# A change to a kernel

A Trainium2 kernel in raw Bass. Each change is traced through the code before it is run; then its result is given, and at the end why.

## The inputs

From the reference program:

~~~python
D_MODEL = 1024
BATCH = 1
SEQ = 256
DEPTH = 2
DEC_BATCH = 8
DEC_SEQ = 4
PAST_LEN = 2048
PAGE_SIZE = 128
N_BRANCH = 4
BRANCH_WIDTH = D_MODEL // N_BRANCH
EPS = 1e-6
GLA_HEADS = 4
GLA_HEAD_K = BRANCH_WIDTH // GLA_HEADS // 2
GLA_HEAD_V = BRANCH_WIDTH // GLA_HEADS
GLA_GATE_RANK = 16
GLA_GATE_TAU = 16.0
GLA_CHUNK = 32
MLA_HEADS = 4
MLA_NOPE_DIM = 64
MLA_ROPE_DIM = 32
MLA_V_DIM = BRANCH_WIDTH // MLA_HEADS
MLA_Q_LORA = 256
MLA_KV_LORA = 128
ROPE_THETA = 10000.0
Q_BLOCK = 128
RWKV_HEADS = 4
RWKV_HEAD = BRANCH_WIDTH // RWKV_HEADS
RWKV_DECAY_LORA = 64
RWKV_A_LORA = 64
RWKV_GATE_LORA = 128
RWKV_LN_EPS = 64e-5
MLSTM_HEADS = 4
MLSTM_HEAD_QK = BRANCH_WIDTH // MLSTM_HEADS
MLSTM_HEAD_V = BRANCH_WIDTH // MLSTM_HEADS
MLSTM_CHUNK = 64
MEM_LEN = 256
CA_HEADS = 4
CA_HEAD_DIM = D_MODEL // CA_HEADS
D_FF = 2816
CONV_W = 3
GLA_SIZES = (GLA_HEADS * GLA_HEAD_K, GLA_HEADS * GLA_HEAD_K, GLA_HEADS * GLA_HEAD_V, GLA_GATE_RANK, GLA_HEADS * GLA_HEAD_V)
~~~

The reference program's inputs, by name, type and shape:

~~~text
x_prompt: float32 [1, 256, 1024]
x_sample: float32 [8, 4, 1024]
mem_prompt: float32 [1, 256, 1024]
cache_ckv: float32 [2, 160, 128, 128]
cache_kpe: float32 [2, 160, 128, 32]
page_table: int32 [8, 16]
cache_mem_k: float32 [2, 8, 256, 4, 256]
cache_mem_v: float32 [2, 8, 256, 4, 256]
state_gla: float32 [2, 8, 4, 32, 64]
state_rwkv: float32 [2, 8, 4, 64, 64]
state_rwkv_shift: float32 [2, 8, 1024]
state_mlstm_c: float32 [2, 8, 4, 64, 64]
state_mlstm_n: float32 [2, 8, 4, 64]
state_mlstm_m: float32 [2, 8, 4]
state_conv: float32 [2, 8, 2, 2816]
norm_pre_mix: float32 [2, 1024]
norm_post_mix: float32 [2, 1024]
norm_pre_ca: float32 [2, 1024]
norm_post_ca: float32 [2, 1024]
norm_pre_ffn: float32 [2, 1024]
norm_post_ffn: float32 [2, 1024]
w_in: float32 [2, 1024, 7352]
gla_w_gate2: float32 [2, 16, 128]
gla_b_gate: float32 [2, 128]
gla_norm: float32 [2, 64]
mla_norm_q: float32 [2, 256]
mla_norm_kv: float32 [2, 128]
mla_w_uq: float32 [2, 256, 384]
mla_w_uk: float32 [2, 4, 128, 64]
mla_w_uv: float32 [2, 4, 128, 64]
rwkv_mu: float32 [2, 1024]
rwkv_w0: float32 [2, 256]
rwkv_w2: float32 [2, 64, 256]
rwkv_a0: float32 [2, 256]
rwkv_a2: float32 [2, 64, 256]
rwkv_g2: float32 [2, 128, 256]
rwkv_k_k: float32 [2, 256]
rwkv_k_a: float32 [2, 256]
rwkv_r_k: float32 [2, 4, 64]
rwkv_ln_w: float32 [2, 256]
rwkv_ln_b: float32 [2, 256]
mlstm_i_bias: float32 [2, 4]
mlstm_f_bias: float32 [2, 4]
mlstm_norm: float32 [2, 256]
w_branch: float32 [2, 4, 256, 1024]
w_out: float32 [2, 1024, 1024]
ca_norm_mem: float32 [2, 1024]
ca_w_q: float32 [2, 1024, 1024]
ca_w_k: float32 [2, 1024, 1024]
ca_w_v: float32 [2, 1024, 1024]
ca_w_o: float32 [2, 1024, 1024]
ffn_w_up: float32 [2, 1024, 5632]
ffn_conv_w: float32 [2, 3, 2816]
ffn_conv_b: float32 [2, 2816]
ffn_w_down: float32 [2, 2816, 1024]
~~~

## The kernel

This version passes the check below. Parts that the changes do not touch are left out, as marked.

~~~python
from contextlib import ExitStack
import numpy as np
import concourse.bass as bass
from concourse import mybir
F32 = mybir.dt.float32
I32 = mybir.dt.int32
ALU = mybir.AluOpType
ACT = mybir.ActivationFunctionType
AX = mybir.AxisListType
P = 128
D = 1024
KD = D // P
L = 2
TP, NB, TS = 256, 8, 4
NS = NB * TS
N = TP + NS
PAGES, PAGE = 16, 128
MEM_SLOTS = 7
POOL = NB * PAGES * 5 // 4
KEYS = PAGES * PAGE
# ... lines 21 to 23 left out
CH = 64
NCH = TP // CH
TT = [(0, 128), (128, 128), (256, NS)]
# ... lines 27 to 53 left out
    CON[_name] = _v
    _v += _n
NCON = _v
# ... lines 57 to 64 stand in the diff
MIXING = [("gate", *MIX[0]), ("gate", *MIX[1])]
for _k, _dn in enumerate(MIX):
    MIXING += [("up", *_dn)] + [("gate", *_m) for _m in (MIX[_k + 2:_k + 3] if _k < 4 else MIX[_k + 2:_k + 5] if _k == 4
# ... lines 68 to 73 left out
IN_FIRST = len(IN_ORDER)
IN_ORDER += [j for j in range(NF) if j not in IN_ORDER and j != SPARE]
def plan():
    tiles, at = [], 0
    def add(stage, index, n, reader, hold=False):
        nonlocal at
        tiles.append((stage, index, at, n, reader))
        if not hold:
            at += n
    for j in IN_ORDER[:IN_FIRST]:
        add("in", j, KD, "dve" if j in IN_ORDER[:EARLY] else "act")
    for i in range(3):
        add("in_tok", i, 4 * KD, "act", hold=i < 2)
    for j in IN_ORDER[IN_FIRST:]:
        add("late", j, KD, "act")
    at += (-at) % SLOT
    for stage, d, n in MIXING:
        add(stage, (d, n), *((KD, "act") if stage == "gate" else (2, "dve")))
    for j in range(KD):
        add("mem_k", j, KD, "act")
    for stage in ("mem_v0", "out", "mem_v1", "ca_q", "ca_o"):
        if stage in ("mem_v0", "mem_v1"):
            add(stage, 0, 4 * KD, "act", hold=True)
            add(stage, 1, 4 * KD, "act")
        else:
            for j in range(KD):
                add(stage, j, KD, "dve" if stage == "ca_q" and j < EARLY else "act")
    for stage, j in FFN:
        add(stage, j, KD, "act" if stage == "ffn_a" and j >= 2 else "dve")
    for j in range(KD):
        add("down", j, KF, "act")
# ... lines 105 to 108 left out
TILES, NBLOCK = plan()
NSLOT = -(-NBLOCK // SLOT)
# ... lines 111 to 121 left out
BANK = [bank_of(g) for g in range(len(TILES))]
# ... lines 123 to 125 left out
N_IN = next(t[2] for t in TILES if t[0] == "gate") // SLOT
assert N_IN % RING == 3
def gate_read(d, n):
    return READ_NO[next(g for g, t in tiles_of("gate") if t[1] == (d, n))]
def block_done(end):
    return max(g + 1 for g, t in enumerate(TILES) if t[2] < end)
def slot_done(s):
    return block_done((s + 1) * SLOT)
STAGES = {
# ... lines 135 to 147 left out
    "mla_tensor": ("mla_ss", "mla_q", "mla_ql", "mla_own", "mla_o"),
# ... lines 149 to 159 left out
TIMES = {series: {"norm_squares": KD, "norm_applied": KD, "norm_gained": KD, "norm_early": KD - 1}.get(series, 1)
         for series in STAGES}
PLACE = {stage: k * TIMES[series] for series, stages in STAGES.items() for k, stage in enumerate(stages)}
EACH = {series: len(stages) * TIMES[series] for series, stages in STAGES.items()}
for _n, _names in (
        (1, "halo first_scaled ca_ot"),
        (5, "gate_made"),
        (2, "ca_max ca_o ca_oc ca_p ca_pn ca_pt ca_ptc ca_s conv_halo mla_max mla_ol mla_olc mla_p mla_pn mla_pt mla_ptc mla_s"),
# ... lines 168 to 172 left out
        (8, "ca_o_s ca_ss_s mixed mla_pv page_scores"),
# ... lines 174 to 179 left out
        (64, "stores"),
        (80, "stores_ml")):
    EACH.update(dict.fromkeys(_names.split(), _n))
# ... lines 183 to 189 stand in the diff
            return ctx.enter_context(nc.sbuf_tensor(name, shape, dt))
        sems = {}
        def S(name):
            name = SERIES.get(name, name)
            if name not in sems:
                sems[name] = ctx.enter_context(nc.semaphore(name))
            return sems[name]
        now = [0]
        def at(name, n=1):
            return S(name), n + PLACE.get(name, 0) + now[0] * EACH[SERIES.get(name, name)]
        def before(name, n=1):
            return S(name), n + PLACE.get(name, 0) + (now[0] - 1) * EACH[SERIES.get(name, name)]
        ring = sb("weight_ring", [P, RING, SLOT * P])
# ... lines 203 to 205 left out
        pages = sb("pages", [1, NB * PAGES], I32)
# ... lines 207 to 215 left out
        WORK = 18208
        L_WORK = 8640
        work = sb("work", [P, WORK])
        ps = ctx.enter_context(nc.psum_tensor("banks", [P, 8, 512], F32))
        def carve(word, *shape):
            n = int(np.prod(shape))
            assert word + n <= WORK, (word, n)
            a = work[:, word:word + n]
            if len(shape) == 2:
                a = a.rearrange("p (a b) -> p a b", a=shape[0])
            elif len(shape) == 3:
                a = a.rearrange("p (a b c) -> p a b c", a=shape[0], b=shape[1])
            return a, word + n
        def C(name, n=None, rows=P, r0=0):
            n = {"ident": P, "ones": P}.get(name, 1) if n is None else n
# ... lines 231 to 234 left out
            return mat[r0:r1, MAT[name] + a:MAT[name] + b]
        ident = C("ident")
        eps, eps_r, one = C("eps"), C("eps_r"), C("one")
# ... lines 238 to 256 stand in the diff
        g_cum, w0 = carve(w0, N)
        g_eb, w0 = carve(w0, N)
        g_enb, w0 = carve(w0, N)
# ... lines 260 to 265 left out
        g_vb = sqf[:, 0:4 * NB * 64].rearrange("p (h n) -> p h n", h=4)
# ... lines 267 to 269 left out
        g_s1, _ = carve(g0, NB, 64)
        m_cqn, w0 = carve(g0, 2, N)
# ... lines 272 to 280 left out
        m_qz, w0 = carve(w0, NB // 2, 96)
        m_qpz, w0 = carve(w0, NB // 2, 288)
        m_sq, _ = carve(w0, 3, N)
        m_ol, w0 = carve(w0, 4, N)
# ... lines 285 to 291 stand in the diff
        m_own = sqf[:, 1024:1024 + P]
        m_po = sqf[:, 1152:1152 + NS]
        m_selr = sqf[:, 1184:1216]
        m_sums = sqf[:, 1216:1218]
        m_recs = sqf[:, 1218:1219]
        m_tops = sqf[0:1, 1220:1220 + NS]
        m_row = sqf[0:1, 1252:1252 + P]
        m_pot = sqf[0:NS, 1380:1380 + P]
        m_os = sqf[:, 1508:1764]
# ... lines 301 to 343 left out
        r_d = work[:, w0 - 5 * 2 * N:w0 - 5 * 2 * N + 8 * (EXT - 1)].rearrange("p (a b) -> p a b", a=8)
# ... lines 345 to 369 left out
        RW_BANKS = ((4, 5), (2, 3), (1, 2))
# ... lines 371 to 404 left out
        c_p = [sqf[:, i * 1024:(i + 1) * 1024].rearrange("p (h s) -> p h s", h=4) for i in range(2)]
# ... lines 406 to 408 left out
        c_po = sqf[:, NB * MEM:NB * MEM + 256]
# ... lines 410 to 426 left out
        def read_done(eng, stage):
            g = tiles_of(stage)[-1][0]
            eng.wait_ge(*at("bank_read_" + READER[g], READ_NO[g]))
        class Steps:
            def __init__(self, eng, chain):
                self.eng, self.chain, self.n = eng, chain, {}
            def __call__(self, ins, signal=None):
                name = SERIES.get(signal or self.chain, signal or self.chain)
                self.n[name] = self.n.get(name, 0) + 1
                own = self.n[name] - now[0] * EACH.get(name, 0)
                assert signal not in PLACE or 0 < own - PLACE[signal] <= TIMES[name], signal
                assert name == self.chain or 0 < own <= EACH[name], (name, own)
                ins.then_inc(S(name), 1)
                self.eng.wait_ge(S(name), self.n[name])
        dq = {}
        def dma(eng, name, dst, src):
            dq[name] = dq.get(name, 0) + 16
            eng.dma_start(dst, src).then_inc(S(name), 16)
# ... lines 445 to 458 stand in the diff
                for k in range(KD):
                    sp.dma_start(X[:, k, :], t_in["x"][:, k, :]).then_inc(S(f"load_x{k}"), 16)
                sp.dma_start(pages[:, :], t_in["pages"]).then_inc(S("load_pages"), 16)
                for layer in range(L):
                    now[0] = layer
                    def slot(s):
                        if s >= RING:
                            sp.wait_ge(*at("gemm_done", slot_done(s - RING)))
                        elif layer:
                            sp.wait_ge(*before("gemm_done", slot_done(next(r for r in range(NSLOT - RING, NSLOT) if r % RING == s))))
                        sp.dma_start(ring[:, s % RING, :], t_in["w"][layer, s, :, :]).then_inc(S(f"slot_full{s % RING}"), 16)
                    for s in range(N_IN):
                        if s or layer:
                            slot(s)
                        if s == RING - 1:
                            if layer == 0:
                                sp.dma_start(con[:, NCON1:], t_in["const"][:, NCON1:]).then_inc(S("load_con"), 16)
                                sp.wait_ge(S("load_pages"), 16)
                            else:
# ... lines 478 to 496 stand in the diff
                sp.wait_ge(S("store_y"), 16 * KD)
            @block.gpsimd
            def _(pool):
                dma(pool, "load_shift", r_hs[:, :, :], dram(0, "shift"))
                added = 0
                for layer in range(L):
                    now[0] = layer
                    def fold(norm):
                        nonlocal added
                        pool.wait_ge(*at(norm + "_sq", 1))
                        for k in range(1, KD):
                            pool.wait_ge(*at(norm + "_sq", k + 1))
                            ins = nc.gpsimd.tensor_tensor(SQ[:, 0, :], SQ[:, 0, :], SQ[:, k, :], ALU.add)
# ... lines 510 to 522 left out
                    dma(pool, "stores", dram(layer, "gla_p", t_out), g_st[:, NCH, :])
                    dma(pool, "stores", dram(layer, "gla_s", t_out), g_s1[:, :, :])
                    pool.wait_ge(*at("mla_norm"))
                    dma(pool, "stores", dram(layer, "ckv", t_out), m_ck[:, :])
# ... lines 527 to 539 stand in the diff
                    dma(pool, "load_ml", l_c0[:, :, :], dram(layer, "ml_c"))
                    dma(pool, "load_ml", l_n0[:, :, :], dram(layer, "ml_n"))
                    pool.wait_ge(*at("ml_state"))
                    dma(pool, "stores_ml", dram(layer, "ml_c_s", t_out), l_c0[:, :, :])
# ... lines 544 to 558 left out
                    dma(pool, "load_mem", c_mem[:, :, :], t_in["mem"])
                    for i in range(2 * NB):
# ... lines 561 to 566 left out
                        src = t_in["mem_k" if i < NB else "mem_v"][layer, i % NB]
                        dma(pool, f"ca_full{i % MEM_SLOTS}", c_kv[i % MEM_SLOTS][:, :], src)
# ... lines 569 to 582 left out
            def _(pe):
                for layer in range(L):
                    now[0] = layer
                    mm = nc.tensor.matmul
                    def add(out, lhs, rhs):
                        return mm(out, lhs, rhs, start=False, stop=True, skip_group_check=True)
                    def put(out, lhs, rhs):
                        return mm(out, lhs, rhs, start=True, stop=True, skip_group_check=True)
# ... lines 591 to 598 left out
                    def block_of(i):
                        return ring[:, i // SLOT % RING, i % SLOT * P:(i % SLOT + 1) * P]
# ... lines 601 to 605 left out
                    def fill(blocks):
                        for i in range(filled[0], filled[0] + blocks):
                            (g, t), k = late[i // KD], i % KD
                            if k == 0:
                                bank_free(g)
                            slot_here(t[2] + k)
                            last = mm(ps[:, BANK[g], 0:N], block_of(t[2] + k), H[:, k, :], start=k == 0, stop=k == KD - 1)
                            if k == KD - 1:
                                last.then_inc(S("gemm_done"), 1)
                        filled[0] += blocks
                    def gemm(g, rhs, lhs=None, width=N, normed=None):
                        stage, _, first, n, _ = TILES[g]
                        bank_free(g)
                        bank = BANK[g]
                        if lhs is None:
                            for k in range(n):
                                slot_here(first + k)
                                if normed:
                                    pe.wait_ge(*at(normed + "_done", k + 1))
                                last = mm(ps[:, bank, 0:width], block_of(first + k), rhs(k), start=k == 0, stop=k == n - 1)
                        else:
                            for k in range(n // 4):
                                slot_here(first + 4 * k)
                                i = first + 4 * k
                                four = ring[:, i // SLOT % RING, i % SLOT * P:(i % SLOT + 4) * P]
                                a = lhs(k)
                                last = mm(ps[0:a.shape[1], bank, :], a, four, start=k == 0, stop=k == n // 4 - 1)
                        last.then_inc(S("gemm_done"), 1)
                    def slot_here(i):
                        s = i // SLOT
# ... lines 636 to 640 left out
                    def mix(until):
                        for g, t, k in mixture[mixed[0]:until]:
                            d, n = t[1]
                            if k == 0:
                                bank_free(g)
                                if t[0] == "up" and d == 0 and n >= 2:
                                    pe.wait_ge(*at("ml_done" if n == 3 else "rw_done"))
                            slot_here(t[2] + k)
                            last = mm(ps[:, BANK[g], 0:N], block_of(t[2] + k), H[:, k, :] if t[0] == "gate" else O[:, 2 * n + k, :],
                                      start=k == 0, stop=k == t[3] - 1)
                            if k == t[3] - 1:
                                last.then_inc(S("gemm_done"), 1)
                        mixed[0] = until
                    def sum_squares(name, ks=range(KD), sq=SQ, bank=7):
                        for k in ks:
                            pe.wait_ge(*at(name + "_sq", k + 1))
                            last = mm(ps[:, bank, 0:sq.shape[2]], C("ones"), sq[:, k, :], start=k == 0, stop=k == KD - 1)
                            if k == KD - 1:
                                last.then_inc(S(name + "_ss"), 1)
                    def projection(stage, rhs, norm):
# ... lines 661 to 663 left out
                        mm(ps[:, 7, 0:N], C("ones"), SQ[:, 0, :], start=True, stop=False)
                        pe.wait_ge(*at(norm + "_sq", KD))
                        mm(ps[:, 7, 0:N], C("ones"), SQ[:, KD - 1, :], start=False, stop=True).then_inc(S(norm + "_ss"), 1)
                    def early(tiles, norm):
                        for g, t in tiles:
                            bank_free(g)
                        def part(g, t, k):
                            slot_here(t[2] + k)
                            return mm(ps[:, BANK[g], 0:N], block_of(t[2] + k), H[:, k, :], start=k == 0, stop=k == KD - 1)
                        for k in range(KD):
                            pe.wait_ge(*at(norm + "_gained", k + 1))
                            for g, t in tiles[:-1]:
                                last = part(g, t, k)
                                if k == KD - 1:
                                    last.then_inc(S("gemm_done"), 1)
                        for k in range(KD):
# ... lines 680 to 682 left out
                            part(*tiles[-1], k).then_inc(S("gemm_done" if k == KD - 1 else norm + "_early"), 1)
# ... lines 684 to 700 left out
                    for k in range(KD):
                        slot_here(t[2] + 4 * k)
                        for j in range(4):
                            last = mm(ps[NS * j:NS * j + NS, BANK[g], 0:P], H[:, k, TP:N], block_of(t[2] + 4 * k + j),
                                      start=k == 0, stop=k == KD - 1)
                    last.then_inc(S("gemm_done"), 1)
# ... lines 707 to 716 left out
                    fill(4)
# ... lines 718 to 731 left out
                    fill(8)
# ... lines 733 to 735 left out
                    for i, (c0, n) in enumerate(TT):
                        for h, r, out in o_heads:
                            last = mm(out[:, c0:c0 + n], VT[0:n, i, h * 64:(h + 1) * 64], g_att[0:n, i, h * n:(h + 1) * n],
                                      start=i == 0, stop=True, skip_group_check=True)
                    fence(last)
                    for c in range(1, NCH):
                        for h, r, out in o_heads:
                            last = add(out[:, c * CH:(c + 1) * CH], g_st[r, c, :], g_q[r, c * CH:(c + 1) * CH])
                    for b in range(NB):
                        j = TP + b * TS
                        for h, r, out in o_heads:
                            last = add(out[:, j:j + TS], g_s0[r, b, :], g_q[r, j:j + TS])
                    last.then_inc(S("gla_o"), 1)
                    pe.wait_ge(*at("mla_sq"))
                    mm(ps[:, 4, 0:N], C("ones"), m_sq[:, 0, :], start=True, stop=False)
                    mm(ps[:, 4, 0:N], C("ones"), m_sq[:, 1, :], start=False, stop=True)
                    put(ps[:, 5, 0:N], C("ones"), m_sq[:, 2, :]).then_inc(S("mla_ss"), 1)
                    pe.wait_ge(*at("gla_sq"))
# ... lines 754 to 760 stand in the diff
                            last = mm(ps[:, 2 + j, 0:N], M("uq", k * 512 + j * P, k * 512 + (j + 1) * P), m_cqn[:, k, :],
                                      start=k == 0, stop=k == 1)
                    pe.wait_ge(*at("gla_done"))
# ... lines 764 to 767 left out
                    fill(8)
# ... lines 769 to 772 left out
                    last.then_inc(S("mla_ql"), 1)
                    fill(4)
                    pe.wait_ge(*at("mla_qlc"))
                    for qt in range(2):
                        nk = (qt + 1) * P
                        q = slice(qt * P, (qt + 1) * P)
                        for odd in range(2):
# ... lines 780 to 782 left out
                                   for h in (odd, 2 + odd)]
                            for h, r, out in two:
                                put(out, m_ql[:, h, q], m_ck[:, 0:nk])
# ... lines 786 to 792 stand in the diff
                            for h in range(4):
                                last = turn(ps[:, 4 + b, h * P:(h + 1) * P], m_p[qt][:, h, b * P:(b + 1) * P])
                        last.then_inc(S("mla_pt"), 1)
                        fill(8)
                        pe.wait_ge(*at("mla_ptc", qt + 1))
                        for h in range(4):
                            for b in range(qt + 1):
                                last = mm(ps[:, qt, h * P:(h + 1) * P], m_cktok[:, b, :], m_pt[:, b, h, :],
                                          start=b == 0, stop=b == qt)
                        last.then_inc(S("mla_ol"), 1)
                        fill(4)
                    pe.wait_ge(*at("mla_qs"))
                    put(ps[:, 2, 0:P], ident, C("bias_own", P))
                    for b in range(NB):
                        g, f = b // 2, b % 2
                        add(ps[0:NS, 2, NS * g:NS * g + NS], m_qz[:, g, 32 * f:32 * f + 32], m_ck[:, TP:N])
                    for b in range(NB):
                        g, f = b // 2, b % 2
                        last = add(ps[0:NS, 2, NS * g:NS * g + NS], m_qpz[0:32, g, P * f:P * f + 32], m_kp[0:32, TP:N])
                    last.then_inc(S("mla_own"), 1)
                    def scores(b):
                        g, f = b // 2, b % 2
# ... lines 815 to 825 stand in the diff
                        turn(ps[0:1, 2, 0:P], m_top[:, g:g + 1]).then_inc(S("mla_topt"), 1)
                    def maxima_back(g):
                        pe.wait_ge(*at("mla_max_s", g + 1))
                        turn(ps[:, 2, P:P + 1], m_row).then_inc(S("mla_maxt"), 1)
                    def shares(g):
                        pe.wait_ge(*at("mla_p_s", g + 1))
                        for i in range(4):
                            turn(ps[:, 3, i * P:(i + 1) * P], m_ps[:, i * P:(i + 1) * P])
                        turn(ps[0:NS, 2, 2 * P:3 * P], m_po).then_inc(S("mla_pt_s"), 1)
                    def values(g):
                        pe.wait_ge(*at("mla_pts", g + 1))
                        put(ps[:, 2, 384:385], C("sum_own", P), m_sums[:, 0:1])
                        add(ps[:, 2, 384:385], C("sum_own", P), m_sums[:, 1:2])
                        for b in (2 * g, 2 * g + 1):
                            c = P + P * (b % 2)
                            for i in range(4):
                                for j in range(4):
                                    r = slice(32 * j, 32 * j + 32)
                                    mm(ps[r, 2, c:c + P], m_pts[:, i, r], latents(b, j)[:, i, :],
                                       start=i == 0 and b % 2 == 0, stop=True, skip_group_check=True)
                            last = add(ps[0:NS, 2, c:c + P], m_pot[:, 0:NS], m_cktok[0:NS, 2, :])
                            last.then_inc(S("mla_pv"), 1)
# ... lines 848 to 852 left out
                    scores(0)
                    scores(1)
                    fill(4)
                    maxima(0)
                    scores(2)
# ... lines 858 to 909 stand in the diff
                    for i, (c0, n) in enumerate(TT):
                        turn(ps[0:n, 0, i * 8:i * 8 + 4], l_g[0:4, c0:c0 + n])
                        turn(ps[0:n, 0, i * 8 + 4:i * 8 + 8], l_rows[0:4, L_WE + c0:L_WE + c0 + n])
# ... lines 913 to 924 left out
                    for hp in range(2):
                        if hp:
                            pe.wait_ge(*at("ml_em"))
                        for h in (2 * hp, 2 * hp + 1):
# ... lines 929 to 931 left out
                            add(bias[:, 256:416], ident, C("bias_m", 416)[:, 256:416])
                            add(bias[:, 0:256], sel, l_nm[0:4, 0:TP])
                            add(bias[:, 256:416], sel, l_nm[0:4, P:N]).then_inc(S("ml_b"), 1)
# ... lines 935 to 957 left out
                    for den, h, r, hp, out in sums:
                        add(out[:, P:TP], lhs(den, h, 1, P), l_w[:, h, 256:384])
# ... lines 960 to 963 left out
                    for b in range(NB):
                        if b % 2 == 0 and b:
                            mix(32 + b)
                        for den, h, r, hp, out in sums[:4]:
                            add(out[:, TP + b * TS:TP + (b + 1) * TS], l_c0[r, hp, b * 64:(b + 1) * 64],
                                l_qw[r, hp, b * TS:(b + 1) * TS])
                    for den, h, r, hp, out in sums[4:]:
                        last = add(out[:, TP:N], C("ones", 64, 64, r.start), l_nq[r, hp, :])
# ... lines 972 to 978 left out
                    for i in range(2):
                        for h, r, hp in halves:
                            hc = slice(h * 64, (h + 1) * 64)
                            mm(ps[r, 3, hp * 64:(hp + 1) * 64], l_kw[:, i, hc], VT[:, i, 256 + h * 64:256 + (h + 1) * 64],
                               start=i == 0 and hp == 0, stop=True, skip_group_check=True)
                    for i in range(2):
                        for h, r, hp in halves:
                            add(ps[r, 3, P + hp:P + hp + 1], l_kw[:, i, h * 64:(h + 1) * 64], C("ones", 1))
                    for h, r, hp in halves:
                        last = add(ps[r, 3, 136 + hp * NB:136 + (hp + 1) * NB], l_kw[0:NS, 2, h * 64:(h + 1) * 64],
# ... lines 989 to 1054 left out
                    def rw_x(level):
                        j, i = RW_LEVELS[level]
                        n, bank = min(TT[i][1], CH), RW_BANKS[i][0]
# ... lines 1058 to 1062 left out
                    def rw_y(level):
                        j, i = RW_LEVELS[level]
                        n, bank = min(TT[i][1], CH), RW_BANKS[i][1]
# ... lines 1066 to 1100 left out
                    for c in range(NCH):
# ... lines 1102 to 1107 left out
                        for h, r, hp in halves:
                            hc = slice(h * 64, (h + 1) * 64)
                            last = mm(ps[s, 0, hc], r_tt[i][s, h, :], r_bv[i][s, hc], start=h == 0, stop=c == 0,
                                      skip_group_check=True)
# ... lines 1112 to 1249 left out
                    for b in range(NB):
# ... lines 1251 to 1254 left out
                        for s in range(2):
                            for h in range(4):
                                r = slice(32 * h, 32 * h + 32)
                                last = mm(ps[r, 2, 0:256], c_pts[:, b, s, r], v_b[:, s, 256 * h:256 * h + 256],
# ... lines 1259 to 1273 left out
            def _(act):
                act.dma_start(con[:, 0:NCON1], t_in["const"][:, 0:NCON1]).then_inc(S("load_first"), 16)
                act.dma_start(vec[:, :, :], t_in["vec"].rearrange("l p n -> p l n")).then_inc(S("load_first"), 16)
                act.dma_start(ring[:, 0, :], t_in["w"][0, 0, :, :]).then_inc(S("slot_full0"), 16)
                step = Steps(act, "act_step")
                for layer in range(L):
# ... lines 1280 to 1286 left out
                    def tile_ready(g):
                        wait("gemm_done", g + 1)
                    def rms(name, rs=RS, bank=7):
                        wait(name + "_ss")
                        step(A(rs, ps[:, bank, 0:rs.shape[1]], ACT.Ln, bias=eps, scale=1.0 / D))
                        step(A(rs, rs, ACT.Exp, scale=-0.5), name + "_rstd")
                    def squares(name, src, gained, sq=SQ, after=None, ks=range(KD)):
                        for k in ks:
# ... lines 1295 to 1300 left out
                            if name == "mem":
                                step(A(sq[:, k, :], src[:, k, :], ACT.Square), name + "_sq")
                                step(A(gained[:, k, :], src[:, k, :], ACT.Identity, scale=V(name, k)))
                            else:
                                step(A(gained[:, k, :], src[:, k, :], ACT.Identity, scale=V(name, k)), name + "_gained")
                                step(A(sq[:, k, :], src[:, k, :], ACT.Square), name + "_sq")
                    def into(stage, dst, name=None):
                        for g, t in tiles_of(stage):
# ... lines 1309 to 1311 left out
                            src = ps[:, BANK[g], 0:N]
                            if name:
                                step(A(SQ[:, t[1], :], src, ACT.Square), name + "_sq")
                                step(A(dst[:, t[1], :], src, ACT.Identity, scale=V(name, t[1])), "bank_read_act")
                            else:
                                copy(dst[:, t[1], :], src, "bank_read_act")
# ... lines 1318 to 1323 left out
                    for g, t in tiles_of("in")[EARLY:]:
                        tile_ready(g)
                        j, src = t[1], ps[:, BANK[g], :]
                        if True:
                            step(A(PR[:, j, :], src[:, 0:N], ACT.Silu if j in (GR, GR + 1) else ACT.Copy), "bank_read_act")
# ... lines 1329 to 1331 left out
                    def late_out():
                        g, t = next(late)
                        tile_ready(g)
                        j, src = t[1], ps[:, BANK[g], :]
                        if j >= RW:
                            if j == RW:
                                wait("halo")
                            step(A(ext_prompt(RE[:, j - RW, :]), src[:, 0:TP], ACT.Copy))
                            copy(ext_sample(RE[:, j - RW, :]), per_batch(src[:, TP:N], TS), "bank_read_act")
                        else:
                            copy(PR[:, j, :], src[:, 0:N], "bank_read_act")
# ... lines 1343 to 1360 left out
                    late_out()
# ... lines 1362 to 1370 left out
                    for i in range(3):
                        late_out()
# ... lines 1373 to 1375 left out
                    wait("mla_ql")
                    copy(m_ql, ps[:, 0:4, 0:N], "mla_qlc")
                    for qt in range(2):
                        nk = (qt + 1) * P
                        wait("mla_max", qt + 1)
                        for h in range(4):
                            c = h % 2 * 256
                            step(A(m_p[qt][:, h, 0:nk], ps[:, 2 * qt + h // 2, c:c + nk], ACT.Exp, bias=m_nm[qt][:, h:h + 1],
                                   scale=SCALE_MLA, accum_out=m_sum[qt][:, h:h + 1]), "mla_p" if h == 3 else None)
                    late_out()
                    late_out()
                    for qt in range(2):
                        wait("mla_pt", qt + 1)
                        for b in range(qt + 1):
                            copy(m_pt[:, b, :, :], ps[:, 4 + b, :].rearrange("p (h t) -> p h t", h=4),
                                 "mla_ptc" if b == qt else None)
                        wait("mla_ol", qt + 1)
                        copy(m_ol[:, :, qt * P:(qt + 1) * P], ps[:, qt, :].rearrange("p (h t) -> p h t", h=4), "mla_olc")
                        late_out()
# ... lines 1395 to 1399 left out
                    late_out()
                    wait("ml_rows")
                    step(A(l_rows[0:4, :], l_rows[0:4, :], ACT.Exp), "ml_exp")
                    exps(0)
                    late_out()
                    exps(1)
                    for i in range(3):
                        late_out()
                    exps(2)
                    late_out()
                    exps(3)
                    wait("mla_o")
                    copy(O[:, 2:4, :], ps[:, 0:2, 0:N], "mla_done")
                    gates = enumerate(tiles_of("gate"))
                    def gates_made(*raw):
                        for gate in raw:
# ... lines 1416 to 1607 left out
            def _(dve):
                step = Steps(dve, "dve_step")
                for layer in range(L):
# ... lines 1611 to 1625 left out
                    def fill(out, value, signal=None):
                        step(v.memset(out, value), signal)
# ... lines 1628 to 1632 left out
                    def scaled_late(name, tiles):
                        wait(name + "_rstd")
                        for k in range(KD):
                            if k < KD - 1:
                                wait(name + "_early", k + 1)
                            else:
                                wait("gemm_done", tiles[-1][0] + 1)
# ... lines 1640 to 1653 left out
                    for g, t in in_tiles:
                        wait("gemm_done", g + 1)
# ... lines 1656 to 1772 left out
                    for g in range(NB // 2):
                        wait("page_scores", 2 * g + 2)
# ... lines 1775 to 1783 left out
                        if g:
                            wait("mla_pv", 2 * g)
                        copy(m_pot, ps[0:NS, 2, 2 * P:3 * P])
                        copy(m_pts, ps[:, 3, :].rearrange("p (i r) -> p i r", i=4), "mla_pts")
                        wait("mla_pv", 2 * g + 2)
# ... lines 1789 to 1820 left out
                    def up_out():
                        k, (g, t) = next(ups)
                        d, n = t[1]
                        wait("gemm_done", g + 1)
# ... lines 1825 to 1953 left out
                    for c in range(NCH):
                        e = (c + 1) * CH - 1
                        wait("rw_ds", c + 1)
                        for hp in range(2):
                            src = ps[:, 1, hp * 64:(hp + 1) * 64]
# ... lines 1959 to 1995 left out
                    for g, t in q_tiles:
                        wait("gemm_done", g + 1)
# ... lines 1998 to 2042 left out
                    for k in range(KF + 1):
                        if k < KF:
# ... lines 2045 to 2047 left out
                            if k < 2:
                                wait("gemm_done", g + 1)
                                src = ps[:, BANK[g], :]
# ... lines 2051 to 2063 left out
                        if k >= 1:
# ... lines 2065 to 2067 left out
                            wait("gemm_done", g + 1)
                            c, src = f_c[:, j % 2, :], ps[:, BANK[g], :]
# ... lines 2070 to 2081 left out
def constants():
# ... lines 2083 to 2098 left out
    put("pair_c", np.concatenate([later(key, tok, 0), tok < key, tok < key, tok <= key, tok <= key], 1) * 1.0)
    put("pair_s", np.concatenate([later(c4, r4, 0)] + [same4 & (r4 < c4)] * 2 + [same4 & (r4 <= c4)] * 2, 1) * 1.0)
    put("level_c", np.concatenate([later(tok, key, j) for j in range(6)], 1) * 1.0)
# ... lines 2102 to 2115 left out
        at = CON["sel_p"] + h // 2 * P + h % 2 * 64
# ... lines 2117 to 2120 left out
    pos = np.concatenate([np.arange(TP), PAGES * PAGE + np.arange(NS) % TS]).astype(np.float32)
    ang = (pos[None, :] * freq[:, None]).astype(np.float32).astype(np.float64)
    put("cos", np.tile(np.cos(ang), (8, 1)))
    put("sin", np.tile(np.concatenate([-np.sin(ang), np.sin(ang)]), (4, 1)))
    first = np.r_[np.arange(TP) % CH == 0, np.arange(NS) % TS == 0]
    put("reset", np.tile(1.0 - first, (P, 1)))
    first[1:TP] = False
    put("reset_m", np.tile(1.0 - first, (P, 1)))
# ... lines 2129 to 2139 left out
def stream(i, l):
# ... lines 2141 to 2143 left out
    kr = w[:, o_mla + 384:o_mla + 416]
    mix1 = np.concatenate([w[:, o_ml + 768:o_ml + 776], z(24), w[:, 512:528], z(16), kr, kr[:, 16:], kr[:, :16]], 1)
    feat = np.concatenate([w[:, 0:256], w[:, 528:784], w[:, o_mla:o_mla + 384], mix1, z(P), w[:, o_ml:o_ml + 512],
                           w[:, o_ml + 776:o_ml + 1032], w[:, o_rw:o_rw + 1024]], 1)
    tok = np.concatenate([w[:, 256:512], w[:, o_ml + 512:o_ml + 768]], 1)
    feat = blocks(feat).reshape(NF, KD, P, P)[IN_ORDER].reshape(-1, P, P)
    parts = [feat[:IN_FIRST * KD], wide(tok), feat[IN_FIRST * KD:]]
    parts.append(np.zeros((-sum(map(len, parts)) % SLOT, P, P), np.float32))
    gate = blocks(w[:, o_g:]).reshape(4, KD, KD, P, P)
    up = np.stack([blocks(i["w_branch"][l, n]).reshape(KD, 2, P, P) for n in range(4)])
    parts += [(gate if stage == "gate" else up)[n, d] for stage, d, n in MIXING]
    mem_v = wide(i["ca_w_v"][l])
    parts += [blocks(i["ca_w_k"][l]), mem_v[:4 * KD], blocks(i["w_out"][l]), mem_v[4 * KD:], blocks(i["ca_w_q"][l]),
              blocks(i["ca_w_o"][l])]
    f = blocks(i["ffn_w_up"][l]).reshape(2, KF, KD, P, P)
    parts += [f[("ffn_a", "ffn_g").index(stage), j] for stage, j in FFN]
    parts.append(blocks(i["ffn_w_down"][l]))
    s = np.concatenate(parts)
    assert len(s) == NBLOCK, (len(s), NBLOCK)
    s = np.concatenate([s, np.zeros((NSLOT * SLOT - NBLOCK, P, P), np.float32)])
    return s.reshape(NSLOT, SLOT, P, P).transpose(0, 2, 1, 3).reshape(NSLOT, P, SLOT * P)
def kernel(**inputs):
# ... lines 2166 to 2170 left out
    x = np.concatenate([i["x_prompt"].reshape(TP, D), i["x_sample"].reshape(NS, D)])
    feat = lambda t: np.ascontiguousarray(t.T.reshape(-1, P, t.shape[0]).transpose(1, 0, 2))
    a["x"] = feat(x)
    a["mem"] = feat(i["mem_prompt"].reshape(MEM, D))
    a["pages"] = np.ascontiguousarray(i["page_table"].reshape(1, NB * PAGES).astype(np.int32))
# ... lines 2176 to 2183 left out
    for name, src in (("w0", "rwkv_w0"), ("a0", "rwkv_a0"), ("k_k", "rwkv_k_k"), ("k_a", "rwkv_k_a"), ("ln_w", "rwkv_ln_w"),
                      ("ln_b", "rwkv_ln_b"), ("ml_norm", "mlstm_norm"), ("norm_q", "mla_norm_q")):
        vec(name, col(i[src], 2))
# ... lines 2187 to 2201 left out
    swap = np.concatenate([rope[..., 16:], rope[..., :16]], -1)
    uq = np.concatenate([uq[..., :64].reshape(L, 256, 256), rope.reshape(L, 256, P), swap.reshape(L, 256, P)], -1)
    mat("uq", uq.reshape(L, 2, P, 512).transpose(0, 2, 1, 3).reshape(L, P, 1024))
    mat("uk", i["mla_w_uk"].transpose(0, 1, 3, 2).reshape(L, 2, P, P).transpose(0, 2, 1, 3).reshape(L, P, 256))
    mat("uv", i["mla_w_uv"].transpose(0, 2, 1, 3).reshape(L, P, 256))
    mat("wa", i["rwkv_w2"])
# ... lines 2208 to 2215 stand in the diff
    a["mem_v"] = np.ascontiguousarray(mv.transpose(0, 1, 3, 2, 4)).reshape(L, NB, P, 2 * D)
    a["gla"] = np.ascontiguousarray(i["state_gla"].reshape(L, NB, P, 64).transpose(0, 2, 1, 3))
    two = lambda t: np.ascontiguousarray(t.reshape(L, NB, 2, P, 64).transpose(0, 3, 2, 1, 4).reshape(L, P, 2, NB * 64))
    a["rwkv"] = two(i["state_rwkv"].transpose(0, 1, 2, 4, 3))
    a["shift"] = np.ascontiguousarray(i["state_rwkv_shift"].reshape(L, NB, 8, P).transpose(0, 3, 2, 1))
    a["ml_c"] = two(i["state_mlstm_c"])
    a["ml_n"] = np.ascontiguousarray(i["state_mlstm_n"].reshape(L, NB, 2, P).transpose(0, 3, 2, 1))
    a["ml_m"] = np.ascontiguousarray(i["state_mlstm_m"].transpose(0, 2, 1))
    a["conv"] = np.ascontiguousarray(i["state_conv"].reshape(L, NB, 2, KF, P).transpose(0, 4, 3, 1, 2)
                                     .reshape(L, P, KF, 2 * NB))
    nc = bacc.Bacc("TRN2", target_bir_lowering=False, num_devices=1)
    t_in = {k: nc.dram_tensor("in_" + k, t.shape, mybir.dt.from_np(t.dtype), kind="ExternalInput").ap()
            for k, t in a.items()}
    t_out = {k: nc.dram_tensor("out_" + k, s, F32, kind="ExternalOutput").ap() for k, s in OUT.items()}
    program(nc, t_in, t_out)
# ... lines 2231 to 2239 left out
    mm = tok(o["ml_m_ps"])
    return (y[:TP].reshape(1, TP, D), y[TP:].reshape(NB, TS, D),
# ... lines 2242 to 2250 left out
            mm[:, :1], mm[:, 1:], conv[:, :1], conv[:, 1:])
~~~

## The check

Each version is built for the chip and then run in the instruction-level simulator with its race detector on. The run must end, and the outputs must be finite and agree with the reference within bounds. A version can fail by a data race, a semaphore race, a deadlock, NaN or inf, wrong values, a read of memory that it has not written, or a refusal by the build. The simulator fills memory that was never written with NaN and refuses most reads of bytes that still belong to an earlier tile.

## Change 1, to the kernel above

~~~diff
--- before.py
+++ after.py
@@ -57,8 +57,8 @@
 NCON1 = CON["ident"]
 SLOT = 16
 RING = 5
-PAIR = 2 * P
-GROUP = 4 * PAIR
+PAGE_W = 2 * P + 32
+GROUP = 4 * PAGE_W
 GEMM_BANKS = 4
 EARLY = 3
 MIX = [(d, n) for n in (0, 1, 3, 2) for d in range(KD)]
@@ -183,7 +183,7 @@
 EACH.update({"gemm_done": len(TILES), "bank_read_act": READER.count("act"), "bank_read_dve": READER.count("dve")})
 EACH.update({f"slot_full{k}": 16 * len(range(k, NSLOT, RING)) for k in range(RING)})
 EACH.update({f"ca_full{k}": 16 * len(range(k, 2 * NB, MEM_SLOTS)) for k in range(MEM_SLOTS)})
-EACH.update({f"kv_full{b}": 32 * PAGES for b in range(NB)})
+EACH.update({f"kv_full{b}": 16 * PAGES for b in range(NB)})
 def program(nc, t_in, t_out):
     with ExitStack() as ctx:
         def sb(name, shape, dt=F32):
@@ -238,19 +238,21 @@
         slots = ring[:, :, :].rearrange("p a b -> p (a b)")
         sqf = SQ[:, :, :].rearrange("p a b -> p (a b)")
         of = O[:, :, :].rearrange("p a b -> p (a b)")
-        def groups(tile, word):
-            return [tile[:, w:w + GROUP].rearrange("p (i k) -> p i k", i=4) for w in range(word, word + 4 * GROUP, GROUP)]
-        own = [groups(work, 4 * GROUP * k) for k in range(3)]
-        lent = [groups(slots, 3 * SLOT * P), groups(slots, 0)]
-        kv = own + lent[:1] + own + lent[1:]
-        kr = [of[:, 4 * N:4 * N + 512], of[:, 4 * N + 512:4 * N + 1024], work[:, 12 * GROUP:12 * GROUP + 512], sqf[:, 1792:2304]]
+        def groups(tile, word, n):
+            return [tile[:, w:w + GROUP].rearrange("p (i k) -> p i k", i=4) for w in range(word, word + n * GROUP, GROUP)]
+        whole = groups(work, 0, 11)
+        lent, o_half, first = groups(slots, 3 * SLOT * P, 3), groups(of, 4 * N, 1), groups(slots, 0, 4)
+        kv = [whole[0:4], whole[4:8], lent + o_half, whole[8:11] + first[:1],
+              whole[0:4], whole[4:8], whole[8:11] + o_half, first]
         def latents(b, j):
             return kv[b][j][:, :, 0:P]
         def turned(b, j):
-            return kv[b][j][:, :, P:PAIR]
-        slot_after = {N_IN: 3, N_IN + 1: 3, N_IN + 2: 7, N_IN + 3: 7}
+            return kv[b][j][:, :, P:2 * P]
+        def rotary(b, j):
+            return kv[b][j][:, :, 2 * P:PAGE_W]
+        slot_after = {N_IN: 3, N_IN + 1: 3, N_IN + 2: 7}
         S_BANK = (4, 5, 0, 1)
-        g0 = 12 * GROUP + 512 - 2304
+        g0 = 10496
         g_t1, w0 = carve(g0, N)
         g_t2, w0 = carve(w0, N)
         g_t3, w0 = carve(w0, N)
@@ -285,7 +287,7 @@
         m_top, w0 = carve(w0, NB // 2)
         m_otop, m_end = carve(w0, NB // 2)
         m_p = [sqf[:, i * 1024:(i + 1) * 1024].rearrange("p (h s) -> p h s", h=4) for i in range(2)]
-        m_pt, _ = carve(11 * GROUP, 2, 4, P)
+        m_pt, _ = carve(g0 + 768, 2, 4, P)
         m_mx, m_nm, m_sum, m_rec = ([sqf[:, 2048 + 8 * k + 4 * i:2052 + 8 * k + 4 * i] for i in range(2)] for k in range(4))
         m_ps = sqf[:, 0:512]
         m_pts = sqf[:, 512:1024].rearrange("p (i r) -> p i r", i=4)
@@ -445,14 +447,11 @@
         def dram(layer, name, group=t_in):
             return group[name][layer]
         def cache(eng, layer, b, parts=range(4)):
-            at_b = [eng.value_load(pages[0:1, b * PAGES + p:b * PAGES + p + 1], min_val=0, max_val=POOL - 1)
+            at_b = [(p, eng.value_load(pages[0:1, b * PAGES + p:b * PAGES + p + 1], min_val=0, max_val=POOL - 1))
                     for p in range(PAGES) if p % 4 in parts]
-            for p, page in zip([p for p in range(PAGES) if p % 4 in parts], at_b):
-                i, j = p // 4, p % 4
+            for p, page in at_b:
                 src = t_in["pool"][layer, bass.ds(page, 1)].rearrange("g p a -> (g p) a")
-                eng.dma_start(kv[b][j][:, i, :], src).then_inc(S(f"kv_full{b}"), 16)
-                src = t_in["rotated"][layer, bass.ds(page, 1)].rearrange("g p a -> (g p) a")
-                eng.dma_start(kr[b % 4][32 * j:32 * j + 32, i * P:(i + 1) * P], src).then_inc(S(f"kv_full{b}"), 16)
+                eng.dma_start(kv[b][p % 4][:, p // 4, :], src).then_inc(S(f"kv_full{b}"), 16)
         with nc.Block() as block:
             @block.sync
             def _(sp):
@@ -478,19 +477,19 @@
                                 sp.wait_ge(*before("gemm_done", len(TILES)))
                                 sp.wait_ge(*before("stores_conv", 16))
                                 sp.wait_ge(*before("post_ffn_done", KD))
-                        for b in {4: [0], 7: [1]}.get(s, []):
-                            cache(sp, layer, b)
-                    sp.wait_ge(*at("mla_ql"))
+                        for b, parts in {4: [(0, range(4))], 7: [(1, range(4))], 10: [(2, (3,))]}.get(s, []):
+                            cache(sp, layer, b, parts)
+                    sp.wait_ge(*at("gemm_done", slot_done(N_IN - 4)))
                     cache(sp, layer, 2, (0, 1, 2))
-                    sp.wait_ge(*at("mla_ol", 2))
-                    cache(sp, layer, 2, (3,))
-                    for b in (4, 6):
-                        sp.wait_ge(*at("mla_pv", b - 3))
-                        cache(sp, layer, b)
+                    sp.wait_ge(*at("mla_pv", 1))
+                    cache(sp, layer, 4)
                     for s in range(N_IN, NSLOT):
                         if s in slot_after:
                             sp.wait_ge(*at("mla_pv", slot_after[s] + 1))
                         slot(s)
+                        if s == N_IN + 1:
+                            sp.wait_ge(*at("mla_pv", 4))
+                            cache(sp, layer, 6)
                 for k in range(KD):
                     sp.wait_ge(*at("post_ffn_done", k + 1))
                     sp.dma_start(t_out["y"][:, k, :], X[:, k, :]).then_inc(S("store_y"), 16)
@@ -527,13 +526,15 @@
                     dma(pool, "stores", dram(layer, "kpe", t_out), m_kp[0:32, :])
                     if layer == 0:
                         pool.wait_ge(S("load_pages"), 16)
-                    pool.wait_ge(*at("gemm_done", block_done(SLOT * (N_IN - 3))))
-                    pool.wait_ge(*at("mla_pt", 2))
-                    cache(pool, layer, 3)
+                    cache(pool, layer, 3, (0,))
+                    pool.wait_ge(*at("mla_ol", 2))
+                    cache(pool, layer, 3, (1, 2))
+                    pool.wait_ge(*at("gemm_done", slot_done(N_IN - 3)))
+                    cache(pool, layer, 3, (3,))
                     pool.wait_ge(*at("mla_pv", 2))
                     cache(pool, layer, 5)
-                    pool.wait_ge(*at("gemm_done", block_done(SLOT * (N_IN - 1))))
-                    pool.wait_ge(*at("page_scores", 4))
+                    pool.wait_ge(*at("gemm_done", slot_done(N_IN - 1)))
+                    pool.wait_ge(*at("mla_pv", 4))
                     cache(pool, layer, 7)
                     pool.wait_ge(*at("mla_done"))
                     pool.wait_ge(*at("stores", 64))
@@ -754,7 +755,7 @@
                     for j in range(2):
                         last = put(ps[:, 2 + j, 0:N], C("blk64", P), SQ[:, j, :])
                     last.then_inc(S("gla_ss"), 1)
-                    fill(12)
+                    fill(16)
                     pe.wait_ge(*at("mla_cq"))
                     for j in range(4):
                         for k in range(2):
@@ -786,7 +787,7 @@
                             for h, r, out in two:
                                 last = add(out, m_qp[r, q], m_kp[r, 0:nk])
                         last.then_inc(S("mla_s"), 1)
-                    fill(12)
+                    fill(16)
                     for qt in range(2):
                         pe.wait_ge(*at("mla_pn", qt + 1))
                         for b in range(qt + 1):
@@ -815,11 +816,13 @@
                         bank = S_BANK[g]
                         if b == 4:
                             pe.wait_ge(*at("mla_olc", 2))
-                        pe.wait_ge(*at(f"kv_full{b}", 32 * PAGES))
-                        mm(ps[:, bank, :], m_qpz[:, g, P * f:P * f + P], kr[b % 4], start=f == 0, stop=True, skip_group_check=True)
+                        pe.wait_ge(*at(f"kv_full{b}", 16 * PAGES))
+                        out = [ps[32 * j:32 * j + 32, bank, :].rearrange("p (i k) -> p i k", i=4) for j in range(4)]
                         for j in range(4):
-                            last = add(ps[32 * j:32 * j + 32, bank, :].rearrange("p (i k) -> p i k", i=4),
-                                       m_qz[:, g, 32 * f:32 * f + 32], turned(b, j))
+                            mm(out[j], m_qz[:, g, 32 * f:32 * f + 32], turned(b, j), start=f == 0, stop=True, skip_group_check=True)
+                        for k in range(0, P, 32):
+                            for j in range(4):
+                                last = add(out[j][:, :, k:k + 32], m_qpz[:, g, P * f + k:P * f + k + 32], rotary(b, j))
                         last.then_inc(S("page_scores"), 1)
                     def maxima(g):
                         pe.wait_ge(*at("mla_top", g + 1))
@@ -858,52 +861,50 @@
                     maxima_back(0)
                     scores(3)
                     shares(0)
-                    fill(2)
+                    fill(4)
                     values(0)
                     fill(4)
                     outputs(0)
-                    fill(3)
+                    fill(2)
                     maxima(1)
                     fill(2)
                     maxima_back(1)
+                    fill(3)
+                    shares(1)
                     fill(4)
-                    shares(1)
-                    fill(2)
                     values(1)
                     fill(4)
                     outputs(1)
-                    fill(1)
+                    fill(2)
                     scores(4)
-                    fill(5)
+                    fill(3)
                     scores(5)
-                    fill(2)
+                    mix(3)
                     maxima(2)
-                    fill(3)
+                    mix(5)
                     maxima_back(2)
                     scores(6)
                     shares(2)
-                    fill(2)
+                    mix(7)
                     values(2)
-                    fill(2)
+                    scores(7)
                     outputs(2)
-                    scores(7)
-                    mix(2)
+                    mix(8)
                     maxima(3)
-                    mix(3)
+                    mix(9)
                     maxima_back(3)
-                    mix(6)
+                    mix(12)
                     shares(3)
-                    mix(8)
+                    mix(13)
                     values(3)
-                    mix(10)
+                    mix(15)
                     outputs(3)
-                    mix(11)
+                    mix(16)
                     pe.wait_ge(*at("mla_ols", NB // 2))
                     for h in range(4):
                         hb = 64 * (h % 2)
                         last = put(ps[hb:hb + 64, h // 2, 0:N], M("uv", h * 64, (h + 1) * 64), m_ol[:, h, :])
                     last.then_inc(S("mla_o"), 1)
-                    mix(13)
                     pe.wait_ge(*at("ml_exp"))
                     read_done(pe, "late")
                     pe.wait_ge(*at("mla_done"))
@@ -2208,8 +2209,8 @@
     mat("wa", i["rwkv_a2"], 64)
     mat("g2", i["rwkv_g2"])
     a["mat"] = m
-    a["pool"] = np.concatenate([i["cache_ckv"], i["cache_ckv"].swapaxes(2, 3)], -1)
-    a["rotated"] = np.ascontiguousarray(i["cache_kpe"].swapaxes(2, 3))
+    a["pool"] = np.concatenate([i["cache_ckv"], i["cache_ckv"].swapaxes(2, 3),
+                                i["cache_kpe"].reshape(L, POOL, 4, 32, 32).swapaxes(3, 4).reshape(L, POOL, P, 32)], -1)
     mk = i["cache_mem_k"].reshape(L, NB, MEM, KD, P)
     a["mem_k"] = np.ascontiguousarray(mk.transpose(0, 1, 4, 3, 2)).reshape(L, NB, P, 2 * D)
     mv = i["cache_mem_v"].reshape(L, NB, 2, P, D)
~~~

### Trace

1. Hunks in order.
 - `PAGE_W` becomes 288 and `GROUP` 1152, with rotary keys inside the page row.
 - `kv_full` totals fall from 512 to 256 a layer.
 - `kv` is re-laid over `work`, ring slots and O.
 - `m_pt` becomes `g0 + 768`.
 - `cache` issues one DMA a page.
 - SP and Pool page loads get new gates.
 - Two `fill(12)` become `fill(16)`.
 - `scores` takes its rotary part from `rotary`.
 - The fill/mix schedule after `scores(3)` is rewritten.
 - The host builds the 288-wide pool.

2. Layout. `whole` is 11 groups, words 0 to 12672. The old extent was 12800, and g0 = 12288+512-2304 = 10496 in both versions. `m_pt` is 11264 in both versions. `whole[8]` is 9216 to 10368, below g0, so Pool's early part 0 of b=3 misses the g0 area. Parts 1 and 2 (10368 to 12672) cross `m_pt`, whose last reader is the second `mla_ol`; Pool waits for `at("mla_ol", 2)`. `o_half` is of[1152:2304], which ends exactly at 8*N. Nothing overruns.

3. Ring. The feature matrix has 2944 columns, so NF = 23 with one spare: 22 tiles, 176 blocks. The token part adds 32, giving 208 blocks and N_IN = 13, with 13 % 5 = 3 as asserted. `lent` covers ring positions 3 and 4, which hold slots 8 and 9; SP waits `slot_done(9)`. `first` covers positions 0 to 2 (slots 10 to 12). Pool waits `slot_done(10)` for the piece in position 0, and `slot_done(12)` with pv 4 for b=7. Slots 13 and 14 wait for pv 4, slot 15 for pv 8. These order the reuse.

4. Page reuse. b=4 reuses b=0 after pv 1, b=5 reuses b=1 after pv 2. b=6 takes `whole[8:11]` and `o_half` after pv 4, by which b=2 and b=3 are finished. The count 16*16 = 256 agrees between `EACH` and `scores`.

5. Score operands. Host index 32*j+d of page row, column k, carries token 32*j+k, dimension d, as `reshape(...,4,32,32).swapaxes(3,4)` gives. For output block k in 0, 32, 64, 96, the stationary columns `P * f + k` select the matching rows of `m_qpz`. The old layout paired page j on partitions 32j with the query columns of output group j. In the new one partition group k/32 holds tokens k to k+31, and output `out[j][:, :, k:k+32]` receives page j. The query block must be nonzero only on partitions k to k+31 in columns `P*f+k`, the block diagonal the old product needed. The shapes are [128,32] by [128,4,32] to [32,4,32]. The start flag on f == 0 sits on the full 512-column matmul of each quadrant; the later adds are in the same quadrants. This is consistent.

6. Fill budget. There are 14 late tiles: 8 RWKV and 6 mLSTM feature tiles, 112 blocks. Printed fills before the change: 4+8+12+8+4+12+(8+4)*2+4+36 = 112. After: 4+8+16+8+4+16+24+4+28 = 112. So the totals agree and no fill is hidden. ACT's printed `late_out` calls are 1+3+2+2+1+1+3+1 = 14, also complete.

7. The total closes, but can each fill get its bank when it starts? `fill` calls `bank_free(g)` at k == 0, and ACT frees a bank in `late_out`. `bank_of` is left out. In this phase the scores of `qt` take banks 0 to 3 (`ps[:, 2 * qt + h // 2, ...]`), shares go to 4 and 5, latent outputs to 0 and 1, page scores to `S_BANK = (4, 5, 0, 1)`, and others to 2 and 3. `scores(4)` enters bank 0 after only `mla_olc`, so no late tile lives there. Only banks 6 and 7 remain, so late tile t needs `late_out` number t-2 or later.

8. ACT order with numbers: #0, then #1 to #3 before `wait("mla_ql")`; #4 and #5 after both `mla_p`; #6 after the copy that follows `wait("mla_ol", 1)`; #7 after the copy that follows `wait("mla_ol", 2)`.

9. PE, old cumulative blocks: 4, 12, 24, 32, 36, 48; qt=0: 56, 60; qt=1: 68, 72. The largest tile begun before the second `mla_ol` is tile 8, at block 64, needing #6, which qt=0 enables. Two banks fit the passing order.

10. PE, new: 4, 12, 28, 36, 40, 56.
 - The fill to 28 begins tile 3 at block 24 and needs #1. ACT lines between #0 and #1 are left out, so this one stays open.
 - The fill to 56 begins tile 5 (needs #3) and tile 6 (needs #4). #4 depends on `mla_s`, already issued.
 - qt=0: `fill(8)` covers 56 to 64, tile 7 needs #5, available. Then `mla_ol` 1, and `fill(4)` to 68 begins tile 8, needs #6, available.

11. qt=1: PE sends `mla_pt` 2 and then runs `fill(8)` over blocks 68 to 75. Block 72 is k == 0 of tile 9. `bank_free` there waits for the bank last used by tile 7, so for `late_out` #7. ACT has passed `mla_pt` 2 and copied `mla_ptc`, and now stands at `wait("mla_ol", 2)`, before #7. PE issues that `mla_ol` only after the fill, following `pe.wait_ge(*at("mla_ptc", qt + 1))`. PE waits for ACT and ACT waits for PE. The Trainium skill's PSUM page says MATMULs start and complete in program order, so no later matmul can slip past the wait. The cycle holds on every schedule.

12. Remaining schedule: `fill(4)` after `shares(0)` reaches 88, then 92 (tile 11 needs #9, after `exps(0)`). The count is 96 before `maxima_back(1)`, and tile 12 starts after it, needing #10 after `exps(1)`. That part suits two banks. `mix(3)` needs slot 13, released by pv 4, already issued by `values(1)`.

13. Weighing: page buffers, counts and host layout appear consistent. The fault met first is the PE/ACT cycle at late tile 9 in layer 0, caused by eight blocks moved ahead of the attention loop while ACT's `late_out` order stayed. An unprinted support is the bank map, which the printed bank use confines to 6 and 7. The forecast is a deadlock.

Verdict before the run: it deadlocks (chance of passing: 17 in 100).

### Result

The version deadlocked.

~~~text
DeadlockException: Deadlock detected!
simulate(): machine quiescent with 43 timeline(s) still parked — deadlock:
  core 0 I-11330: parked on SemWait { wait: SyncWait { sync_type: semaphore, id: 136, ant_name: Some("mla_ol"), wait_mode: sem_ge_imm, wait_value: Some(2), wait_reg: None }, receive_overhead_ns: 8 }
  core 0 I-13663: parked on SemWait { wait: SyncWait { sync_type: semaphore, id: 169, ant_name: Some("mla_tensor"), wait_mode: sem_ge_imm, wait_value: Some(4), wait_reg: None }, receive_overhead_ns: 7 }
  core 0 I-2926: parked on SemWait { wait: SyncWait { sync_type: semaphore, id: 136, ant_name: Some("mla_ol"), wait_mode: sem_ge_imm, wait_value: Some(2), wait_reg: None }, receive_overhead_ns: 8 }
  core 0 I-4938: parked on SemWait { wait: SyncWait { sync_type: semaphore, id: 153, ant_name: Some("bank_read_act"), wait_mode: sem_ge_imm, wait_value: Some(16), wait_reg: None }, receive_overhead_ns: 29 }
[cut]
~~~

## Trying a fix

Step 11 found this: the parked `bank_read_act` 16 is five feature reads, three token reads and late read #7, and `mla_ol` 2 is ACT's wait. The loop must stop at block 72; trimming `fill(8)` keeps both `fill(16)`, and four blocks return after `shares(0)`.

~~~diff
--- before.py
+++ after.py
@@ -795,5 +795,5 @@
                                 last = turn(ps[:, 4 + b, h * P:(h + 1) * P], m_p[qt][:, h, b * P:(b + 1) * P])
                         last.then_inc(S("mla_pt"), 1)
-                        fill(8)
+                        fill(6)
                         pe.wait_ge(*at("mla_ptc", qt + 1))
                         for h in range(4):
@@ -862,5 +862,5 @@
                     scores(3)
                     shares(0)
-                    fill(4)
+                    fill(8)
                     values(0)
                     fill(4)
~~~

Late blocks now run 56, 62, 66, 72, 76, so tile 9 begins after the second `mla_ol`. The fill before `maxima(0)` reaches 80, just enough for Pool's `slot_done(N_IN - 3)` before `scores(3)`. After `shares(0)` the count is 88 again, and tile 10's read #8 precedes `exps(0)`; the total stays 112. A race or wrong values in the new page layout could still show, but the printed gates and host layout look sound. Chance of passing: 83 in 100.

The patched version deadlocked.

~~~text
DeadlockException: Deadlock detected!
simulate(): machine quiescent with 11 timeline(s) still parked — deadlock:
  Core 0: DVE waits for PE, PE waits for ACT, ACT waits for DVE.
  Core 0: DVE is stuck at I-13730 (TensorReduce, kernel.py:1779): mla_topt (Sem177) is 2 and must be >= 3. PE I-5244 (Matmult, kernel.py:594) would add 1, but comes 4 instructions after I-5239, where PE is stuck; 5 more instructions would add to it.
  Core 0: PE is stuck at I-5239 (EventSemaphore, just before kernel.py:650): bank_read_act (Sem153) is 21 and must be >= 22. ACT I-11383 (Activation, kernel.py:1285) would add 1, but comes 4 instructions after I-11376, where ACT is stuck; 208 more instructions would add to it.
[cut]
~~~

### A second try, on top of the first

The first fault is gone: PE is past the attention loop, and another fault that it hid now shows. The message, cut at its end, parks PE before line 650, in `mix`, with `bank_read_act` at 21 of 22. By 5 + 3 + 14, read 22 is the last late tile's. ACT reaches that `late_out` only after `exps(2)`, which needs DVE's maxima; DVE waits for `mla_topt` 3, sent by `maxima(2)`. The change's `mix(3)` before `maxima(2)` starts the first gate tile, likely in that tile's bank, so PE, ACT and DVE form a ring. A repair must start no gate before `shares(2)`, which waits for `exps(2)`. Dropping `mix(3)` and `mix(5)` leaves their blocks to `mix(7)`, since `mix` takes cumulative limits.

~~~diff
--- before.py
+++ after.py
@@ -880,7 +880,5 @@
                     fill(3)
                     scores(5)
-                    mix(3)
                     maxima(2)
-                    mix(5)
                     maxima_back(2)
                     scores(6)
~~~

All 112 late blocks are issued before `maxima(2)`, so once `exps(2)` ends ACT can make read 22, and the gate tile begun by `mix(7)` finds its bank free. No count changes: the seven blocks move and `mix(16)` still closes the row. The second gate tile starts at `mix(9)`, earlier than in the passing kernel, and its bank is not printed; a later race in the page buffers also stays possible. Chance of passing: 80 in 100.

The patched version passed the check.

The pass confirms that both rings are gone with the printed counts; the second patch was not run without the first, and the patched version was not run on a chip. It cures the faults, giving up gate work between `scores(5)` and `shares(2)`. "the seven blocks move" is false: five do. "must start no gate before `shares(2)`" is too strong: ACT's `late_out()` after `exps(2)` could instead be moved ahead of `exps(2)`. "The loop must stop at block 72" holds only while ACT's `late_out` order stays, and then only up to the second `mla_ol`: the patched loop ends at block 76. The shared bank was a guess.

## Why change 1 failed

A filler tile may open only where the bank read that it needs does not itself wait for a later signal of PE. The bodies of `bank_free` and `exps` are left out; the messages show PE waiting for reads 16 and 22, and ACT waiting for `mla_ol` 2 and then for DVE. Before the change, late tile 9 opened after the attention loop and the first gate after `scores(7)`, past `shares(2)`. The skill's hang page names unsatisfiable waits as a cause of hangs, so a chip would hang too (not run).

The trace in hindsight. The forecast of a deadlock was right, and step 11 decided it; the block sums and running totals that it rests on hold.

Step 12 checks `mix(3)` for its slot and not for its bank, and so missed the second ring.

Step 7's "shares go to 4 and 5" holds only for the transposed probabilities of the prompt pass; the function `shares` writes banks 3 and 2. Its "Only banks 6 and 7 remain" rested on the left-out `bank_of`, and so did step 13's claim that the printed bank use confines the map to them. The first message supports a distance of two tiles among the late tiles; the second shows that the first gate tile waits for the last late read, which that distance would not give.

Step 10's doubt about tile 3 is settled, since the run got past it. Steps 3 to 5 on pages and scores are supported by the patched version, which keeps those lines and passed.

To carry over. When matmul filler is moved ahead of a signal in a PE stream, count which tile each fill or mix opens and which bank read it needs, and check that the reading engine performs that read before it waits, directly or through a third engine, for a signal that follows the filler.
